# A change to a kernel

A Trainium2 kernel in Tile. Each change is traced through the code before it is run; then its result is given, and at the end why.

## The inputs

From the reference program:

~~~python
D_MODEL = 1024
BATCH = 1
SEQ = 256
DEPTH = 1
CHUNK = 64
Q_BLOCK = 128
D_A = D_MODEL // 2
N_A = 64
H_A = D_A // N_A
LORA_W = max(32, int(round(1.8 * D_A ** 0.5 / 32)) * 32)
LORA_A = max(32, int(round(1.8 * D_A ** 0.5 / 32)) * 32)
LORA_G = max(32, int(round(0.6 * D_A ** 0.8 / 32)) * 32)
LNX_EPS = 64e-5
D_B = D_MODEL // 2
HD_B = 64
H_B = D_B // HD_B
D_FF = ((8 * D_MODEL // 3 + 255) // 256) * 256
RMS_EPS = 1e-6
SHIFT_COLS = 3 * D_A + LORA_W + LORA_A + LORA_G
FOX_COLS = 3 * D_B + H_B
IN_COLS = SHIFT_COLS + FOX_COLS + 2 * D_MODEL
GRID_W = 64
CTX_LEN = 256
RET_HEADS = 4
RET_DK = 256
RET_DV = 512
RET_CHUNK = 128
FOURIER_GROUPS = 4
FOURIER_DG = 256
D_FF_2 = 2816
ROPE_BASE = 10000.0
EPS = 1e-6
N_MOD = 9
RET_QK = RET_HEADS * RET_DK
RET_V = RET_HEADS * RET_DV
FOURIER_W = FOURIER_GROUPS * FOURIER_DG
IN_COLS_2 = 2 * RET_QK + 2 * RET_V + FOURIER_W + 2 * D_MODEL
_drawn_inputs = setup_inputs
def setup_inputs(seed=0):
    out = dict(first_inputs(seed))
    for name, value in second_inputs(seed + 1).items():
        if name != "x":
            out[name + "_2"] = value
    return out
def setup_inputs(seed=0):
    import zlib
    import numpy as np
    out = dict(_drawn_inputs(seed))
    spreads = {}
    factors = {'rwkv_w_up': 8.0,
     'rwkv_a0': 5.093,
     'rwkv_k_k': 4.852,
     'rwkv_k_a': 3.773,
     'rwkv_lnx_g': 4.125,
     'rwkv_lnx_b': 8.0,
     'fox_q_norm': 7.586,
     'fox_k_norm': 8.0,
     'ffn2_norm': 2.987,
     'c_ctx_2': 3.62,
     'b_ada_2': 3.15,
     'norm_ffn1_2': 8.0,
     'norm_mix_2': 8.0,
     'ret_gn_w_2': 25.451,
     'norm_ffn2_2': 30.2,
     'norm_final_2': 8.094}
    for name, (base, spread) in spreads.items():
        noise = np.random.default_rng([zlib.crc32(name.encode()), seed]).standard_normal(out[name].shape)
        drawn = base * np.exp(spread * noise) if base else spread * noise
        out[name] = __import__('jax').numpy.asarray(drawn.astype(out[name].dtype))
    for name, factor in factors.items():
        out[name] = (out[name] * factor).astype(out[name].dtype)
    return out
~~~

## The kernel

This version passes the check below. Parts that the changes do not touch are left out, as marked.

~~~python
import math
from contextlib import ExitStack
from functools import partial
from itertools import chain
import numpy as np
import concourse.bass as bass
import concourse.tile as tile
from concourse import mybir
F32 = mybir.dt.float32
F32R = mybir.dt.float32r
U32 = mybir.dt.uint32
AF = mybir.ActivationFunctionType
ALU = mybir.AluOpType
AX = mybir.AxisListType
P = 128
S = 256
D = 1024
DFF = 2816
EPS = 1e-6
LNX_EPS = 64e-5
H_A, N_A = 8, 64
DECAY_C = math.exp(-0.5)
NEG = -1.0e30
WB = 4
FM = 0
W1, W2, W3 = 0, 0, 0
LV = 0b1010101
FOX = 1
GR = 2
MB = 5
F1 = 0.75
F2 = 0.25
ROWS = {}
# ... lines 34 to 39 left out
NROWS = _r
CONST = {}
# ... lines 42 to 46 left out
NCONST = _c
def _consts():
    t = np.zeros((P, NCONST), np.float64)
    def put(name, a, p0=0):
        c, k = CONST[name]
        assert a.shape[1] == k, (name, a.shape)
        t[p0:p0 + a.shape[0], c:c + k] = a
# ... lines 54 to 70 left out
        c, _ = CONST["diff"]
        t[:, c + n * S:c + (n + 1) * S] = ii - jj
    row = np.repeat(np.arange(4, dtype=np.float32), 64)
    col = np.tile(np.arange(64, dtype=np.float32), 4)
# ... lines 75 to 80 left out
def _dft():
    j = np.arange(256)
    th = 2 * np.pi * ((j[:, None] * j[None, :]) % 256) / 256
    return np.concatenate([np.cos(th), np.sin(th), np.cos(th), -np.sin(th)], 1).astype(np.float32) / np.float32(16)
# ... lines 85 to 98 left out
def prep(inp):
    g = {k: np.ascontiguousarray(np.asarray(v)) for k, v in inp.items()}
    def sq(n):
        return g[n][0] if g[n].ndim == 3 else g[n]
    rows = np.zeros((NROWS, P), np.float32)
    def put(name, v, w=P):
        r, k = ROWS[name]
        v = np.asarray(v).reshape(k, -1)
        rows[r:r + k, :v.shape[1]] = v
# ... lines 108 to 123 left out
    put("qn", np.tile(g["fox_q_norm"][0], 2))
    put("kn", np.tile(g["fox_k_norm"][0], 2))
# ... lines 126 to 135 left out
    out = {
        "x": g["x"][0], "ctx": g["ctx_2"][0], "rows": rows, "cst": _consts(), "dft": _dft(), "msk": _masks(),
        "lora": lora.reshape(P, 1536), "fbias": g["fox_f_bias"], "decays": np.concatenate([g["decay_fwd_2"], g["decay_bwd_2"]], 1),
        "lnx_g": g["rwkv_lnx_g"], "lnx_b": g["rwkv_lnx_b"], "final_norm": g["final_norm"][None], "norm_final": g["norm_final_2"][None],
        "gn_w": g["ret_gn_w_2"], "b_ada": g["b_ada_2"], "w_ada": sq("w_ada_2"),
        "f1w1": sq("ffn1_w1"), "f1w3": sq("ffn1_w3"), "f1w2": sq("ffn1_w2"),
        "f2w1": sq("ffn2_w1"), "f2w3": sq("ffn2_w3"), "f2w2": sq("ffn2_w2"),
        "w_in": win, "rproj": sq("rwkv_proj"), "fproj": sq("fox_proj"), "w_out": sq("w_out"),
        "g1w13": sq("w13_ffn1_2"), "g1w2": sq("w2_ffn1_2"), "g2w13": sq("w13_ffn2_2"), "g2w2": sq("w2_ffn2_2"),
        "qk2": qk, "win2": win2[:, 2048:], "pret": sq("p_ret_2"), "pfour": sq("p_four_2"), "w_out2": sq("w_out_2"),
    }
    return {k: np.ascontiguousarray(v) for k, v in out.items()}
def unit(gen):
    for y in gen:
        if y:
            return
class Kernel:
    def __init__(self, es, tc, A):
        self.tc, self.nc, self.A, self.es = tc, tc.nc, A, es
        pool = lambda **kw: es.enter_context(tc.tile_pool(**kw))
        self.pers = pool(name="pers", bufs=1)
        self.wp = pool(name="wp", bufs=1)
        self.xp = pool(name="xp", bufs=1)
        self.sp = pool(name="sp", bufs=2)
        self.mm = pool(name="mm", bufs=MB, space=bass.MemoryType.PSUM)
        self.sm = pool(name="sm", bufs=8 - MB, space=bass.MemoryType.PSUM)
        self.filler = None
        self.midway = False
        self.micro = []
        self.credit = 0.0
    def scope(self, name, side=None, bufs=1):
        return self.tc.tile_pool(name=name, bufs=bufs, side=side)
    def acc(self):
        return self.mm.tile([P, 512], F32, tag="mm", name="acc")
    def ps(self):
        return self.sm.tile([P, 512], F32, tag="sm", name="ps")
    def dump(self, name, ap):
        if "dbg_" + name in self.A:
            self.nc.sync.dma_start(out=self.A["dbg_" + name], in_=ap)
    def copy(self, out, in_, scale=1.0):
        self.nc.scalar.activation(out, in_, AF.Copy, scale=scale)
    def step(self):
        if self.filler is None:
            return 1
        try:
            y = next(self.filler)
        except StopIteration:
            self.filler = None
            y = 1
        self.midway = y == 0
        return y
    def fill(self, n):
        while n > 0 and self.filler is not None:
            n -= self.step()
    def fill_mm(self, n=1):
        for _ in range(n):
            self.step()
    def settle(self):
        while self.midway:
            self.step()
    def run(self, gen, rate=0.0, other=None):
        for y in gen:
            if y == 0 and self.micro:
                self.micro.pop(0)()
            self.credit += rate * y
            while self.credit >= 1.0:
                self.credit -= 1.0
                if other is None:
                    self.fill(1)
                else:
                    unit(other)
    def split(self, hi, lo, src):
        self.copy(hi, src)
        self.nc.vector.tensor_sub(lo, src, hi.bitcast(F32))
    def wraw(self, src, k0, nk, c0, n):
        raw = self.wp.tile([P, 2048], F32, tag="raw", name="raw", bufs=3)
        rv = raw[:, :nk * n].rearrange("p (k c) -> p k c", k=nk)
        self.nc.sync.dma_start(out=rv, in_=src[k0 * P:(k0 + nk) * P, c0:c0 + n].rearrange("(k p) c -> p k c", p=P))
        return rv
    def weights(self, src, k0, nk, c0, n, per):
        raw = self.wraw(src, k0, nk, c0, n).rearrange("p k c -> p (k c)")
        for h in range(0, nk, per):
            m = min(per, nk - h)
            hi = self.wp.tile([P, 1024], F32R, tag="whi", name="whi", bufs=WB)
            lo = self.wp.tile([P, 1024], F32R, tag="wlo", name="wlo", bufs=WB)
            self.split(hi[:, :m * n], lo[:, :m * n], raw[:, h * n:(h + m) * n])
            yield [(k0 + h + i, hi[:, i * n:(i + 1) * n], lo[:, i * n:(i + 1) * n]) for i in range(m)]
    @staticmethod
    def plan(nk, n):
        per = max(1, 1024 // n)
        if n > 256:
            per = min(per, 2)
        return min(nk, 2 * per), min(nk, per)
    def mm3(self, acc, xh, xl, wh, wl, start, stop):
        mm = self.nc.tensor.matmul
        mm(acc, lhsT=xh, rhs=wh, start=start, stop=False)
        yield 0
        mm(acc, lhsT=xh, rhs=wl, start=False, stop=False)
        yield 0
        mm(acc, lhsT=xl, rhs=wh, start=False, stop=stop)
        yield 0
    def lin(self, accs, X, kx, src, wk0, nk, c0, n, tail=0):
        u, per = self.plan(nk, n)
        held = []
        def mms(part, toks):
            for k, wh, wl in part:
                i = k - wk0
                for t in toks:
                    c = slice(t * P, (t + 1) * P)
                    yield from self.mm3(accs[t][:, :n], X[0][:, kx + i, c], X[1][:, kx + i, c], wh, wl, i == 0, i == nk - 1)
        halves = math.ceil(nk / per)
        done = 0
        for k0 in range(0, nk, u):
            for part in self.weights(src, wk0 + k0, min(u, nk - k0), c0, n, per):
                done += 1
                if done > halves - tail:
                    held.append(part)
                    for _ in mms(part, (0,)):
                        pass
                else:
                    yield from mms(part, (0, 1))
            if not held:
                yield 1
        if held:
            for part in held:
                for _ in mms(part, (1,)):
                    pass
            yield 1
    def linT(self, outs, X, src, c0, n, nk=8, widths=None):
        u, per = self.plan(nk, n)
        mm = self.nc.tensor.matmul
        for k0 in range(0, nk, u):
            for part in self.weights(src, k0, min(u, nk - k0), c0, n, per):
                for f, o in enumerate(outs):
                    w = widths[f] if widths else P
                    f0 = sum(widths[:f]) if widths else f * P
                    first = f % 2 == 0 or widths is not None
                    last = f % 2 == 1 or f == len(outs) - 1 or widths is not None
                    for k, wh, wl in part:
                        a, b = wh[:, f0:f0 + w], wl[:, f0:f0 + w]
                        mm(o[:w], lhsT=a, rhs=X[0][:, k, :], start=k == 0 and first, stop=False)
                        yield 0
                        mm(o[:w], lhsT=a, rhs=X[1][:, k, :], start=False, stop=False)
                        yield 0
                        mm(o[:w], lhsT=b, rhs=X[0][:, k, :], start=False, stop=k == nk - 1 and last)
                        yield 0
            yield 1
    def tsplit(self, src, nb, hi, lo, wcol=None, bcol=None):
        nc = self.nc
        ps = self.ps()
        for i in range(nb):
            nc.tensor.transpose(ps[:, i * P:(i + 1) * P], src[:, i * P:(i + 1) * P], self.ident)
        pv = ps[:, :nb * P].rearrange("p (b t) -> p b t", b=nb)
        if wcol is not None:
            raw = self.sp.tile([P, 4, P], F32, tag="sa", name="nraw", bufs=3)
            nc.vector.tensor_mul(raw[:, :nb], pv, wcol[:, :, None].to_broadcast([P, nb, P]))
            if bcol is not None:
                nc.vector.tensor_add(raw[:, :nb], raw[:, :nb], bcol[:, :, None].to_broadcast([P, nb, P]))
            pv = raw[:, :nb]
        self.split(hi, lo, pv)
    def rstd(self, ss, eps, n=1):
        e = self.sp.tile([P, 16], F32, tag="rs_e", name="rs_e", bufs=4)
        r = self.sp.tile([P, 16], F32, tag="rs_r", name="rs_r", bufs=4)
        self.nc.gpsimd.tensor_scalar_add(e[:, :n], ss, eps)
        self.nc.gpsimd.tensor_tensor(r[:, :n], e[:, :n], self.nhalf[:, :n], ALU.pow)
        return r[:, :n]
    def rms(self, xt):
        ss = self.sp.tile([P, 1], F32, tag="ss", name="ss", bufs=4)
        xs = self.sp.tile([P, D], F32, tag="xs", name="xs", bufs=2)
        self.nc.scalar.activation(xs, xt, AF.Square, scale=1.0 / 32.0, accum_out=ss)
        return xs, self.rstd(ss, EPS)
    def norm_T(self, xt, X, t, wcol, bcol=None):
        xs, r = self.rms(xt)
        self.nc.vector.tensor_scalar_mul(xs, xt, r)
        for b in range(2):
            c = slice(4 * b, 4 * b + 4)
            self.tsplit(xs[:, b * 512:(b + 1) * 512], 4, X[0][:, c, t * P:(t + 1) * P], X[1][:, c, t * P:(t + 1) * P],
                        wcol[:, c], None if bcol is None else bcol[:, c])
    def xT(self):
        return (self.xp.tile([P, 8, S], F32R, tag="xh", name="xh", bufs=2), self.xp.tile([P, 8, S], F32R, tag="xl", name="xl", bufs=2))
    def ffn(self, hp, X, w1, w3, o3, w2, update, acc, sp):
        nc = self.nc
        k0 = 0
        for cols in ((512, 512), (512, 512), (512, 256)):
            nkt = sum(cols) // P
            hh = hp.tile([P, 8, S], F32R, tag="hh", name="hh")
            hl = hp.tile([P, 8, S], F32R, tag="hl", name="hl")
            kt = 0
            for n in cols:
                c0 = (k0 + kt) * P
                a = [acc(), acc()]
                yield from self.lin(a, X, 0, w1, 0, 8, c0, n)
                sa = []
                for t in range(2):
                    s = sp.tile([P, 512], F32, tag="sa", name="sa", bufs=3 if sp is self.sp else 2)
                    nc.scalar.activation(s[:, :n], a[t][:, :n], AF.Silu)
                    sa.append(s)
                b = [acc(), acc()]
                yield from self.lin(b, X, 0, w3, 0, 8, o3 + c0, n)
                for t in range(2):
                    nc.vector.tensor_mul(sa[t][:, :n], sa[t][:, :n], b[t][:, :n])
                    self.tsplit(sa[t], n // P, hh[:, kt:kt + n // P, t * P:(t + 1) * P], hl[:, kt:kt + n // P, t * P:(t + 1) * P])
                kt += n // P
            update(0, 0, None)
            for j in range(2):
                y = [acc(), acc()]
                yield from self.lin(y, (hh, hl), 0, w2, k0, nkt, j * 512, 512, tail=WB if j and k0 + nkt == DFF // P else 0)
                for t in range(2):
                    update(t, j, y[t])
            k0 += nkt
    def upd_half(self, xt):
        def f(t, j, y):
            if y is None:
                return
            c = xt[:, t, j * 512:(j + 1) * 512]
            self.nc.vector.scalar_tensor_tensor(c, y, 0.5, c, ALU.mult, ALU.add)
        return f
    def upd_gate(self, xt, gate):
        G = []
        def f(t, j, y):
            if y is None:
                if not G:
                    G.append(gate())
                return
            c = xt[:, t, j * 512:(j + 1) * 512]
            m = self.sp.tile([P, 512], F32, tag="sa", name="gy", bufs=3)
            self.nc.vector.tensor_mul(m, y, G[-1][:, j * 512:(j + 1) * 512])
            self.nc.vector.tensor_add(c, c, m)
        return f
    def setup(self):
        nc, A, pers = self.nc, self.A, self.pers
        self.x = pers.tile([P, 2, D], F32, name="x_sb")
        ncp = CONST["diff"][0]
        self.cst = pers.tile([P, ncp], F32, name="cst")
        self.ident = self.C("ident")
        rows = self.sp.tile([P, P], F32, tag="rows", name="rows", bufs=2)
        nc.sync.dma_start(out=self.x[:, 0], in_=A["x"][0:P])
        nc.sync.dma_start(out=rows[:NROWS], in_=A["rows"])
        nc.sync.dma_start(out=self.ident, in_=A["cst"][:, :P])
        nc.sync.dma_start(out=self.x[:, 1], in_=A["x"][P:2 * P])
        self.nhalf = pers.tile([P, 16], F32, name="nhalf")
        nc.gpsimd.memset(self.nhalf, -0.5)
        self.cols = pers.tile([P, NROWS], F32, name="cols")
        ps = self.ps()
        nc.tensor.transpose(ps[:, :NROWS], rows[:NROWS], self.ident[:NROWS, :NROWS])
        nc.vector.tensor_copy(self.cols, ps[:, :NROWS])
        self.mods = pers.tile([P, 2, 72], F32, name="mods")
    def setup_rest(self):
        nc, A, pers = self.nc, self.A, self.pers
        rows2 = self.sp.tile([P, P], F32, tag="rows", name="rows2", bufs=2)
        ncp = CONST["diff"][0]
        nc.gpsimd.dma_start(out=rows2[:72], in_=A["b_ada"].rearrange("a (r c) -> (a r) c", c=P))
        nc.gpsimd.dma_start(out=self.cst[:, P:], in_=A["cst"][:, P:ncp])
        self.bada = pers.tile([P, 72], F32, name="bada")
        ps = self.ps()
        nc.tensor.transpose(ps[:, :72], rows2[:72], self.ident[:72, :72])
        nc.vector.tensor_copy(self.bada, ps[:, :72])
        self.cs = pers.tile([P, 2, 8], F32, name="cs")
        r = ROWS["c"][0]
        nc.scalar.activation(self.cs, self.cols[:, r:r + 16].rearrange("p (w k) -> p w k", w=2), AF.Silu)
        self.fb = pers.tile([P, 8], F32, name="fb")
        nc.gpsimd.dma_start(out=self.fb, in_=A["fbias"].to_broadcast([P, 8]))
        yield 1
    def C(self, name):
        c, k = CONST[name]
        return self.cst[:, c:c + k]
    def R(self, name):
        r, k = ROWS[name]
        return self.cols[:, r:r + k]
    def ada(self, ap, chunks):
        nc = self.nc
        late = []
        for j in chunks:
            both = j < 10
            accs = [ap.tile([P, 512], F32, tag="ada%d" % w, name="ada%d" % w, bufs=3) for w in range(1 + both)]
            for u in range(2):
                raw = self.wraw(self.A["w_ada"], 4 * u, 4, j * 512, 512)
                for i in range(4):
                    for w, acc in enumerate(accs):
                        c = self.cs[:, w, 4 * u + i:4 * u + i + 1]
                        if u == 0 and i == 0:
                            (nc.scalar.mul if w else nc.vector.tensor_scalar_mul)(acc, raw[:, i], c)
                        elif w == 0:
                            nc.vector.scalar_tensor_tensor(acc, raw[:, i], c, acc, ALU.mult, ALU.add)
                        else:
                            t = ap.tile([P, 512], F32, tag="adat", name="adat", bufs=2)
                            nc.scalar.mul(t, raw[:, i], c)
                            nc.gpsimd.tensor_add(acc, acc, t)
                if u == 0:
                    yield 1
            self.micro.extend(late)
            late = self.ada_sums(j, accs)
            yield 1
        self.micro.extend(late)
    def ada_sums(self, j, accs):
        nc, n = self.nc, len(accs)
        ps = []
        def sum_of(w, b):
            if not ps:
                ps.append(self.ps())
            nc.tensor.matmul(ps[0][:, w * 4 + b:w * 4 + b + 1], lhsT=accs[w][:, b * P:(b + 1) * P], rhs=self.C("ones")[:, 0:1], start=True, stop=True)
        def finish():
            nc.vector.tensor_add(self.mods[:, 0:n, 4 * j:4 * j + 4], ps[0][:, :4 * n].rearrange("p (w b) -> p w b", w=n),
                                 self.bada[:, None, 4 * j:4 * j + 4].to_broadcast([P, n, 4]))
        return [partial(sum_of, w, b) for w in range(n) for b in range(4)] + [finish]
    def modcols(self, norm, i, w):
        sc = self.mods[:, w, (3 * i + 1) * 8:(3 * i + 2) * 8]
        sh = self.mods[:, w, 3 * i * 8:(3 * i + 1) * 8]
        ws = self.sp.tile([P, 8], F32, tag="ws", name="ws", bufs=4)
        self.nc.vector.scalar_tensor_tensor(ws, sc, 1.0, self.R(norm), ALU.add, ALU.mult)
        return ws, sh
    def gate(self, i, w, scale):
        nc = self.nc
        G = self.sp.tile([P, D], F32, tag="G", name="G", bufs=1)
        for h in range(2):
            ps = self.ps()
            for b in range(4):
                dg = self.sp.tile([P, P], F32, tag="dg", name="dg", bufs=2)
                k = (3 * i + 2) * 8 + 4 * h + b
                nc.vector.tensor_scalar_mul(dg, self.ident, self.mods[:, w, k:k + 1])
                nc.tensor.matmul(ps[:, b * P:(b + 1) * P], lhsT=self.C("ones"), rhs=dg, start=True, stop=True)
            self.copy(G[:, h * 512:(h + 1) * 512], ps, scale=scale)
        return G
    def context_ffn(self, cp):
        nc, A = self.nc, self.A
        for t in range(2):
            nc.gpsimd.dma_start(out=self.ctx[:, t], in_=A["ctx"][t * P:(t + 1) * P])
        X = self.xT()
        while self.micro:
            self.micro.pop(0)()
        m = self.modcols("n_ffn1_2", 0, 1)
        for t in range(2):
            self.norm_T(self.ctx[:, t], X, t, *m)
        yield 1
        yield from self.ffn(cp, X, A["g1w13"], A["g1w13"], DFF, A["g1w2"], self.upd_gate(self.ctx, lambda: self.gate(0, 1, 0.5)), self.acc, cp)
    def context_kv(self, keep):
        nc, A = self.nc, self.A
        X = self.xT()
        m = self.modcols("n_mix_2", 1, 1)
        for t in range(2):
            self.norm_T(self.ctx[:, t], X, t, *m)
        yield 1
        for h in range(4):
            a = self.acc()
            yield from self.linT([a[:, :S], a[:, S:]], X, A["qk2"], h * 512 + S, S)
            self.copy(keep["kc"][:, 2 * h:2 * h + 2, :].rearrange("p a b -> p (a b)"), a)
        for h in range(4):
            a = [self.acc(), self.acc()]
            yield from self.lin(a, X, 0, A["win2"], 0, 8, h * 512, 512)
            for t in range(2):
                self.split(keep["vh"][:, t, h * 512:(h + 1) * 512], keep["vl"][:, t, h * 512:(h + 1) * 512], a[t])
    def fox(self, fp, X, OT):
        nc = self.nc
        pf = fp.tile([P, 2, 1544], F32, name="pf")
        for j in range(4):
            a = [self.acc(), self.acc()]
            yield from self.lin(a, X, 0, self.A["w_in"], 0, 8, 1696 + j * 386, 386)
            for t in range(2):
                self.copy(pf[:, t, j * 386:(j + 1) * 386], a[t][:, :386])
        z = fp.tile([P, 2, 8], F32, name="fz")
        na = fp.tile([P, 2, 8], F32, name="fna")
        nc.vector.tensor_add(z, pf[:, :, 1536:1544], self.fb[:, None, :].to_broadcast([P, 2, 8]))
        nc.vector.scalar_tensor_tensor(na, z, -1.0, z, ALU.mult, ALU.min)
        nc.scalar.activation(na, na, AF.Exp)
        nc.scalar.activation(na, na, AF.Ln, bias=1.0)
        nc.vector.tensor_scalar_min(z, z, 0.0)
        nc.vector.tensor_sub(z, z, na)
        tri, ones, tri_ones = self.C("tri"), self.C("ones"), self.cst[:, CONST["tri"][0]:CONST["tri"][0] + 256]
        ct = fp.tile([P, 2, 8], F32, name="ct")
        cT = fp.tile([8, S], F32, name="cT")
        ps = self.ps()
        nc.tensor.matmul(ps[:, 0:8], lhsT=tri, rhs=z[:, 0], start=True, stop=True)
        nc.tensor.matmul(ps[:, 8:16], lhsT=tri, rhs=z[:, 1], start=True, stop=False)
        nc.tensor.matmul(ps[:, 8:16], lhsT=ones, rhs=z[:, 0], start=False, stop=True)
        nc.vector.tensor_copy(ct.rearrange("p t h -> p (t h)"), ps[:, :16])
        ps = self.ps()
        nc.tensor.matmul(ps[:8, :S], lhsT=z[:, 0], rhs=tri_ones, start=True, stop=False)
        nc.tensor.matmul(ps[:8, P:S], lhsT=z[:, 1], rhs=tri, start=False, stop=True)
        self.copy(cT, ps[:8, :S], scale=-1.0)
        qk = fp.tile([P, 1], F32, name="qk")
        nc.vector.scalar_tensor_tensor(qk, self.R("qn"), 0.125, self.R("kn"), ALU.mult, ALU.mult)
        qT = fp.tile([P, 4, S], F32, name="qT")
        kT = fp.tile([P, 4, S], F32, name="kT")
        for t in range(2):
            sq = self.sp.tile([P, D], F32, tag="xs", name="fsq", bufs=2)
            nc.scalar.activation(sq, pf[:, t, :D], AF.Square, scale=0.125)
            ss = self.sp.tile([P, 16], F32, tag="ss", name="fss", bufs=4)
            nc.vector.tensor_reduce(ss, sq.rearrange("p (h d) -> p h d", h=16), AX.X, ALU.add)
            r = self.rstd(ss, EPS, 16)
            pv = pf[:, t, :D].rearrange("p (h d) -> p h d", h=16)
            nc.vector.tensor_mul(pv, pv, r[:, :, None].to_broadcast([P, 16, 64]))
            for o, w in ((kT, None), (qT, qk)):
                c0 = 512 if w is None else 0
                ps = self.ps()
                for b in range(4):
                    nc.tensor.transpose(ps[:, b * P:(b + 1) * P], pf[:, t, c0 + b * P:c0 + (b + 1) * P], self.ident)
                dst, src = o[:, :, t * P:(t + 1) * P], ps.rearrange("p (b t) -> p b t", b=4)
                if w is None:
# ... lines 534 to 536 left out
        o = fp.tile([P, 2, 512], F32, name="fo")
        fm = self.C("fmask")
        for h in range(8):
# ... lines 540 to 542 left out
            selh = self.ident[:8, h:h + 1].to_broadcast([8, P])
            for i, (c0, n) in enumerate(((0, P), (P, S))):
                nc.tensor.matmul(ps[:, c0:c0 + n], lhsT=q[:, i * P:(i + 1) * P], rhs=k[:, :n], start=True, stop=False)
                nc.tensor.matmul(ps[:, c0:c0 + n], lhsT=selh, rhs=cT[:, :n], start=False, stop=True)
            pr = fp.tile([P, 384], F32, tag="fpr", name="fpr", bufs=2)
            st = fp.tile([P, 4], F32, tag="fst", name="fst", bufs=2)
            for i, (c0, n) in enumerate(((0, P), (P, S))):
                c = slice(c0, c0 + n)
                nc.vector.scalar_tensor_tensor(pr[:, c], ps[:, c], ct[:, i, h:h + 1], fm[:, c], ALU.add, ALU.add)
                nc.vector.tensor_reduce(st[:, i:i + 1], pr[:, c], AX.X, ALU.max, negate=True)
# ... lines 553 to 557 left out
            pT = fp.tile([P, 384], F32, tag="fpT", name="fpT", bufs=2)
# ... lines 559 to 567 left out
        for t in range(2):
            self.tsplit(o[:, t], 4, OT[0][:, :, t * P:(t + 1) * P], OT[1][:, :, t * P:(t + 1) * P])
        yield 1
    def rwkv_lora(self, mp, X):
        nc, A = self.nc, self.A
        lora = mp.tile([P, 3, 512], F32, name="lora")
        nc.gpsimd.dma_start(out=lora, in_=A["lora"].rearrange("p (a b) -> p a b", a=3))
        a = [self.acc()[:, :S], self.acc()[:, :S]]
        yield from self.linT(a, X, A["w_in"], 1536, 160, widths=[64, 96])
        twa = mp.tile([65, S], F32, name="twa")
        sg = mp.tile([96, S], F32, name="sg")
        nc.gpsimd.memset(twa[64:65], 1.0)
        omu = mp.tile([P, 14], F32, name="omu")
# ... lines 581 to 587 left out
    def shift(self, o, u, mu):
        nc = self.nc
        nc.gpsimd.memset(o[:, 0:1], 0.0)
        nc.scalar.activation(o[:, 1:S], u[:, 0:S - 1], AF.Identity, scale=mu[0])
        nc.vector.scalar_tensor_tensor(o, u, mu[1], o, ALU.mult, ALU.add)
    def rwkv(self, rp, X, lora, twa, omu, V, Y, bon):
        nc, A = self.nc, self.A
        mm = nc.tensor.matmul
        msk = rp.tile([P, 1280], mybir.dt.uint8, name="msk")
        for c in range(0, 1280, 640):
            raw = self.sp.tile([P, D], F32, tag="xs", name="mraw", bufs=2)
            nc.gpsimd.dma_start(out=raw[:, :640], in_=A["msk"][:, c:c + 640])
            nc.gpsimd.tensor_copy(msk[:, c:c + 640], raw[:, :640])
        G = rp.tile([P, 4, 2, S], F32, name="G")
        L = rp.tile([P, 4, P], F32, name="L")
        Xi = rp.tile([P, 4, P], F32, name="Xi")
        Yi = rp.tile([P, 4, P], F32, name="Yi")
        Pm = rp.tile([P, 4, P], F32, name="Pm")
        Sb = rp.tile([P, P], F32, name="Sb")
# ... lines 607 to 609 left out
        for p in range(4):
            a, av = self.acc(), self.acc()
            u = [a[:, :S], a[:, S:], av[:, :S]]
            self.settle()
            yield from self.linT(u, X, A["w_in"], p * 384, 384)
            pr, pk, pv = (rp.tile([P, S], F32, name=n) for n in ("pr", "pk", "pv"))
            for i, o in enumerate((pr, pk, pv)):
                self.shift(o, u[i], [m[:, 4 * i + p:4 * i + p + 1] for m in (self.R("mu_rkv"), omu)])
            col = lambda n: self.R(n)[:, p:p + 1]
            sgm = rp.tile([P, 2, P], F32, name="sgm")
            ag = rp.tile([P, S], F32, name="ag")
# ... lines 621 to 627 left out
            kk = rp.tile([P, S], F32, name="kk")
            sq = rp.tile([P, S], F32, name="sq")
# ... lines 630 to 634 left out
            ss = self.sp.tile([P, 4], F32, tag="ss", name="kss", bufs=4)
            nc.vector.tensor_scalar_max(ss, ps[:, :4], 1e-24)
            rn = self.sp.tile([P, 4], F32, tag="rs_r", name="krn", bufs=4)
# ... lines 638 to 647 left out
            E = rp.tile([P, 2, 130], F32, name="E")
            En = rp.tile([P, 2, P], F32, name="En")
            nc.scalar.activation(E, cum[:, :, :130], AF.Exp)
            nc.scalar.activation(En, cum[:, :, 1:129], AF.Exp, scale=-1.0)
            sc = rp.tile([P, 1], F32, name="sc")
            nc.vector.tensor_mul(sc, E[:, 0, 128:129], E[:, 1, 129:130])
            c2 = lambda ap: ap.rearrange("p (c t) -> p c t", c=2)
            AR = rp.tile([P, 2, 2, P], F32, name="AR")
            BK = rp.tile([P, 2, S], F32, name="BK")
# ... lines 657 to 671 left out
            BT = rp.tile([P, 2, P], F32, name="BT")
# ... lines 673 to 675 left out
            for e in range(2):
                r = slice(e * 64, (e + 1) * 64)
                ps = self.ps()
                for c in range(2):
                    mm(ps[:, c * P:(c + 1) * P], lhsT=AR[r, c, 0], rhs=BK[r, 0, c * P:(c + 1) * P], start=True, stop=True)
                nc.vector.copy_predicated(L.rearrange("p (c e) t -> p c e t", e=2)[:, :, e], msk[:, None, 2 * P:3 * P].to_broadcast([P, 2, P]), ps[:, :S].rearrange("p (c t) -> p c t", c=2))
            for m in range(4):
                c, e = divmod(m, 2)
                r = slice(e * 64, (e + 1) * 64)
                ps = self.ps()
                for i in range(2):
# ... lines 687 to 692 left out
            for lv in range(7):
                m = 1 << lv
                right = lambda t: t.rearrange("p a (b w m) -> p a b w m", w=2, m=m)[:, :, :, 1, :]
                left = lambda t: t.rearrange("p a (b w m) -> p a b w m", w=2, m=m)[:, :, :, 0, :]
                blk = lambda t: t.rearrange("p (a b m) -> p a b m", a=4, m=m)
                o = 384 + lv * 128
                my, mx = (msk[:, o + 64 * i:o + 64 * (i + 1)].rearrange("p (b m) -> p b m", m=m)[:, None].to_broadcast([P, 4, 64 // m, m]) for i in range(2))
# ... lines 700 to 723 left out
            for c in range(2):
                Z = rp.tile([P, P], F32, name="Z")
                U = rp.tile([P, P], F32, name="U")
                hd = [(e, 2 * c + e, slice(e * 64, (e + 1) * 64), V[:, c, p * P + e * 64:p * P + (e + 1) * 64]) for e in range(2)]
                ps = self.ps()
                if c:
# ... lines 730 to 746 left out
                if c == 0:
# ... lines 748 to 750 left out
                    for e in range(2):
                        r = slice(e * 64, (e + 1) * 64)
                        nc.vector.tensor_scalar_mul(Sb[r, r], ps[r, r], sc[r])
            yield 1
    def rwkv_out(self, fp, lora, sg, V, Y, bon, YT):
        nc, A = self.nc, self.A
        lg = fp.tile([P, 512], F32, name="lg")
        lb = fp.tile([P, 512], F32, name="lb")
        nc.gpsimd.dma_start(out=lg, in_=A["lnx_g"].to_broadcast([P, 512]))
        nc.gpsimd.dma_start(out=lb, in_=A["lnx_b"].to_broadcast([P, 512]))
        for t in range(2):
            y = Y[:, t].rearrange("p (h d) -> p h d", h=8)
            hb = lambda ap: ap[:, :, None].to_broadcast([P, 8, 64])
            s = self.sp.tile([P, 8], F32, tag="ss", name="ys", bufs=4)
            nc.vector.tensor_reduce(s, y, AX.X, ALU.add)
            nc.vector.tensor_scalar_mul(s, s, -1.0 / 64)
            nc.vector.tensor_add(y, y, hb(s))
            sq = self.sp.tile([P, 512], F32, tag="xs", name="ysq", bufs=2)
            nc.scalar.activation(sq, Y[:, t], AF.Square, scale=0.125)
            s2 = self.sp.tile([P, 8], F32, tag="ss", name="ys2", bufs=4)
# ... lines 771 to 780 left out
            nc.vector.tensor_mul(Y[:, t], Y[:, t], ps)
            self.tsplit(Y[:, t], 4, YT[0][:, :, t * P:(t + 1) * P], YT[1][:, :, t * P:(t + 1) * P])
            self.fill(1)
        yield 1
    def mix1_out(self, fp, X, YT, OT):
        nc, A = self.nc, self.A
        M = fp.tile([P, 2, D], F32, name="M")
        self.settle()
        for j in range(2):
            for n, (Z, proj) in enumerate(((OT, "fproj"), (YT, "rproj"))):
                a = [self.acc(), self.acc()]
                yield from self.lin(a, X, 0, A["w_in"], 0, 8, 3240 + (1 - n) * D + j * 512, 512)
                gs = []
                for t in range(2):
                    s = self.sp.tile([P, 512], F32, tag="sa", name="gs", bufs=3)
                    nc.scalar.activation(s, a[t], AF.Sigmoid)
                    gs.append(s)
                a = [self.acc(), self.acc()]
                yield from self.lin(a, Z, 0, A[proj], 0, 4, j * 512, 512)
                for t in range(2):
                    m = M[:, t, j * 512:(j + 1) * 512]
# ... lines 802 to 806 left out
        X = self.xT()
        for t in range(2):
            for j in range(2):
                c = slice(4 * j, 4 * j + 4)
                self.tsplit(M[:, t, j * 512:(j + 1) * 512], 4, X[0][:, c, t * P:(t + 1) * P], X[1][:, c, t * P:(t + 1) * P])
        self.fill(2)
        for j in range(2):
            y = [self.acc(), self.acc()]
            yield from self.lin(y, X, 0, A["w_out"], 0, 8, j * 512, 512, tail=WB * j)
            for t in range(2):
                c = self.x[:, t, j * 512:(j + 1) * 512]
                nc.vector.tensor_add(c, c, y[t])
        yield 1
    def mixer1(self):
        X = self.xT()
# ... lines 822 to 824 left out
        with self.scope("mx") as mp:
            OT = (mp.tile([P, 4, S], F32R, name="oh"), mp.tile([P, 4, S], F32R, name="ol"))
            V = mp.tile([P, 2, 512], F32, name="V")
            Y = mp.tile([P, 2, 512], F32, name="Y")
            bon = mp.tile([P, 2, 8], F32, name="bon")
# ... lines 830 to 834 left out
            with self.scope("mo") as fp:
                YT = (fp.tile([P, 4, S], F32R, name="yh"), fp.tile([P, 4, S], F32R, name="yl"))
# ... lines 837 to 839 left out
    def retention(self, rp, X, keep, r):
        nc, A = self.nc, self.A
        mm = nc.tensor.matmul
        c0, c1 = CONST["diff"][0], CONST["cos"][0]
        diff = rp.tile([P, 512], F32, name="diff")
        nc.gpsimd.dma_start(out=diff, in_=A["cst"][:, c0:c1])
        trig = self.sp.tile([P, D], F32, tag="G", name="trig", bufs=1)
        nc.gpsimd.dma_start(out=trig[:, :768], in_=A["cst"][:, c1:])
        two = lambda ap: ap.rearrange("p (a b) -> p a b", a=2)
        lg = rp.tile([P, 8], F32, name="lg2")
        l2 = rp.tile([P, 8], F32, name="l2")
# ... lines 851 to 856 left out
        ng = rp.tile([P, 8], F32, name="ng")
        lw = rp.tile([P, 8], F32, name="lw")
        nc.vector.tensor_scalar_mul(ng, lg, -1.0)
        nc.vector.tensor_scalar_mul(lw, lg, 256.0)
        def project_out(h, RT):
            for j in range(2):
                y = [self.acc(), self.acc()]
                yield from self.lin(y, RT, 0, A["pret"], 4 * h, 4, j * 512, 512)
                for t in range(2):
                    c = r[:, t, j * 512:(j + 1) * 512]
                    if h == 0:
                        self.copy(c, y[t])
                    else:
                        nc.vector.tensor_add(c, c, y[t])
        pending = None
        for h in range(4):
            dec = self.sp.tile([P, D], F32, tag="xs", name="dec", bufs=2)
            d, e = dec[:, :512], dec[:, 512:]
            f, b, nb = lg[:, h:h + 1], lg[:, 4 + h:5 + h], ng[:, 4 + h:5 + h]
            t = self.sp.tile([P, 512], F32, tag="sa", name="dt", bufs=3)
# ... lines 877 to 883 left out
            t = self.sp.tile([P, 512], F32, tag="sa", name="dt2", bufs=3)
# ... lines 885 to 887 left out
            a = [self.acc(), self.acc()]
            yield from self.linT([a[0][:, :S], a[0][:, S:], a[1][:, :S], a[1][:, S:]], X, A["qk2"], h * 512, 512)
            rot = []
            for i, n in enumerate(("rq", "rk")):
                o = rp.tile([P, 2, S], F32, name=n)
                for j, op in ((0, ALU.subtract), (1, ALU.add)):
                    t = self.sp.tile([P, 512], F32, tag="sa", name="rt", bufs=3)
# ... lines 895 to 899 left out
            a = [self.acc(), self.acc()]
            yield from self.lin(a, X, 0, A["win2"], 0, 8, h * 512, 512)
            vh, vl = rp.tile([P, 2, 512], F32R, name="vh"), rp.tile([P, 2, 512], F32R, name="vl")
            for t in range(2):
                self.split(vh[:, t], vl[:, t], a[t])
            ph, pl = rp.tile([P, 4, S], F32R, name="ph"), rp.tile([P, 4, S], F32R, name="pl")
            kc = keep["kc"][:, 2 * h:2 * h + 2]
            for g, (kk, dc) in enumerate(((rot[1], d), (kc, e))):
# ... lines 908 to 911 left out
                t = self.sp.tile([P, 512], F32, tag="sa", name="pt", bufs=3)
                nc.vector.scalar_tensor_tensor(t, ps, 1.0 / 16, dc, ALU.mult, ALU.mult)
                self.split(ph[:, 2 * g:2 * g + 2], pl[:, 2 * g:2 * g + 2], two(t))
            a = [self.acc(), self.acc()]
            yield from self.lin(a, X, 0, A["win2"], 0, 8, 2048 + h * 512, 512)
            gw = rp.tile([P, 512], F32, name="gw")
            nc.gpsimd.dma_start(out=gw, in_=A["gn_w"][:, h * 512:(h + 1) * 512].to_broadcast([P, 512]))
            RT = (rp.tile([P, 4, S], F32R, name="rh"), rp.tile([P, 4, S], F32R, name="rl"))
            vc = [keep[n][:, :, h * 512:(h + 1) * 512] for n in ("vh", "vl")]
            sgs = []
            for t in range(2):
                sg = rp.tile([P, 512], F32, tag="sg", name="sg", bufs=2)
                nc.scalar.activation(sg, a[t], AF.Silu)
                nc.vector.tensor_mul(sg, sg, gw)
                sgs.append(sg)
            for t in range(2):
                o = self.acc()
                for j in range(4):
                    w = (vh[:, j], vl[:, j]) if j < 2 else (vc[0][:, j - 2], vc[1][:, j - 2])
                    c = slice(t * P, (t + 1) * P)
                    yield from self.mm3(o, ph[:, j, c], pl[:, j, c], *w, j == 0, j == 3)
                st = self.sp.tile([P, 6], F32, tag="bst", name="bst", bufs=2)
                mv = self.sp.tile([P, 2], F32, tag="bmv", name="bmv", bufs=2)
# ... lines 935 to 937 left out
                on = self.sp.tile([P, 512], F32, tag="sa", name="on", bufs=3)
                nc.vector.tensor_scalar(on, o, mv[:, 0:1], rs, ALU.subtract, ALU.mult)
                nc.vector.tensor_mul(on, on, sgs[t])
                self.tsplit(on, 4, RT[0][:, :, t * P:(t + 1) * P], RT[1][:, :, t * P:(t + 1) * P])
            pending = (h, RT)
            yield 1
        a = [self.acc(), self.acc()]
        yield from self.lin(a, X, 0, A["win2"], 0, 8, 4096, 512)
        yield from project_out(*pending)
        return a
    def fourier(self, fp, X, FT, first):
        nc, A = self.nc, self.A
        for q in range(2):
            if q == 0:
                a = first
            else:
                a = [self.acc(), self.acc()]
                yield from self.lin(a, X, 0, A["win2"], 0, 8, 4096 + q * 512, 512)
            fh, fl = fp.tile([P, 2, 512], F32R, name="fh"), fp.tile([P, 2, 512], F32R, name="fl")
            for t in range(2):
                self.split(fh[:, t], fl[:, t], a[t])
            (cs, cn), = [list(self.weights(A["dft"], 0, 2, 0, 512, 2)) + list(self.weights(A["dft"], 0, 2, 512, 512, 2))]
            gh, gl = fp.tile([P, 4, 512], F32R, name="gh"), fp.tile([P, 4, 512], F32R, name="gl")
            for f in range(4):
                acc = self.acc()
                for t, wh, wl in cs:
                    yield from self.mm3(acc, fh[:, t, f * P:(f + 1) * P], fl[:, t, f * P:(f + 1) * P], wh, wl, t == 0, t == 1)
                self.split(gh[:, f], gl[:, f], acc)
            for g in range(2):
                acc = self.acc()
                for d in range(2):
                    for part in range(2):
                        for k, wh, wl in cn:
                            o = acc[:, d * S:(d + 1) * S]
                            w = slice(part * S + d * P, part * S + (d + 1) * P)
                            m = slice(part * S, (part + 1) * S)
                            yield from self.mm3(o, wh[:, w], wl[:, w], gh[:, 2 * g + k, m], gl[:, 2 * g + k, m], part == 0 and k == 0, part == 1 and k == 1)
                b = 4 * q + 2 * g
                self.split(FT[0][:, b:b + 2], FT[1][:, b:b + 2], acc.rearrange("p (d t) -> p d t", d=2))
            yield 1
    def mix2_out(self, fp, X, FT, r):
        nc, A = self.nc, self.A
        for j in range(2):
            gs = {}
            for n, c0 in ((0, 5120), (1, 6144)):
                a = [self.acc(), self.acc()]
                yield from self.lin(a, X, 0, A["win2"], 0, 8, c0 + j * 512, 512)
                for t in range(2):
                    s = fp.tile([P, 512], F32, tag="sg", name="gs", bufs=2)
# ... lines 987 to 991 left out
            a = [self.acc(), self.acc()]
            yield from self.lin(a, FT, 0, A["pfour"], 0, 8, j * 512, 512)
            for t in range(2):
                c = r[:, t, j * 512:(j + 1) * 512]
                nc.vector.tensor_mul(gs[t], gs[t], a[t])
                nc.vector.tensor_add(c, c, gs[t])
        X = self.xT()
        for t in range(2):
            for j in range(2):
                c = slice(4 * j, 4 * j + 4)
                self.tsplit(r[:, t, j * 512:(j + 1) * 512], 4, X[0][:, c, t * P:(t + 1) * P], X[1][:, c, t * P:(t + 1) * P])
        yield 1
        upd = self.upd_gate(self.x, lambda: self.gate(1, 0, 1.0))
        upd(0, 0, None)
        for j in range(2):
            y = [self.acc(), self.acc()]
            yield from self.lin(y, X, 0, A["w_out2"], 0, 8, j * 512, 512, tail=WB * j)
            for t in range(2):
                upd(t, j, y[t])
        yield 1
    def mixer2(self, keep, kscope):
        X = self.xT()
# ... lines 1014 to 1017 left out
        with self.scope("mr") as mp:
            r = mp.tile([P, 2, D], F32, name="r")
# ... lines 1020 to 1022 left out
            with self.scope("ft") as fp:
                FT = (fp.tile([P, 8, S], F32R, name="fth"), fp.tile([P, 8, S], F32R, name="ftl"))
                yield from self.fourier(fp, X, FT, first)
                yield from self.mix2_out(fp, X, FT, r)
    def final(self, norm, out=None):
        nc = self.nc
        w = self.sp.tile([P, D], F32, tag="G", name="fn", bufs=1)
        nc.gpsimd.dma_start(out=w, in_=self.A[norm].to_broadcast([P, D]))
        for t in range(2):
            xt = self.x[:, t]
            xs, rs = self.rms(xt)
            nc.vector.scalar_tensor_tensor(xt if out is None else xs, xt, rs, w, ALU.mult, ALU.mult)
            if out is not None:
                nc.sync.dma_start(out=out[t * P:(t + 1) * P], in_=xs)
    def block_ffn(self, norm, w1, w3, o3, w2, mod=None, pre=0):
        X = self.xT()
        m = (self.R(norm),) if mod is None else self.modcols(norm, mod, 0)
        for t in range(2):
            self.norm_T(self.x[:, t], X, t, *m)
        self.fill(pre)
        upd = self.upd_half(self.x) if mod is None else self.upd_gate(self.x, lambda: self.gate(mod, 0, 0.5))
        A = self.A
        with self.scope("ffn") as fp:
            yield from self.ffn(fp, X, A[w1], A[w3], o3, A[w2], upd, self.acc, self.sp)
    def whole(self, out):
        self.setup()
        right = ExitStack()
        cx = right.enter_context(self.scope("cx", side="right"))
        self.ctx = cx.tile([P, 2, D], F32, name="ctx_sb")
# ... lines 1052 to 1062 left out
        keep = dict(kc=self.ctx.rearrange("p a (b c) -> p (a b) c", c=S), vh=kp.tile([P, 2, 2048], F32R, name="vch"), vl=kp.tile([P, 2, 2048], F32R, name="vcl"))
# ... lines 1064 to 1071 left out
        for _ in ad:
# ... lines 1073 to 1082 left out
OUT = "out_0_dram"
def kernel(**inputs):
    import concourse.bacc as bacc
    from concourse.bass_utils import run_bass_kernel_spmd
    arrays = {"in_" + k + "_dram": v for k, v in prep(inputs).items()}
    nc = bacc.Bacc("TRN2", target_bir_lowering=False, num_devices=1)
    A = {k[3:-5]: nc.dram_tensor(k, v.shape, mybir.dt.from_np(v.dtype), kind="ExternalInput").ap() for k, v in arrays.items()}
    out = nc.dram_tensor(OUT, (S, D), F32, kind="ExternalOutput").ap()
    with tile.TileContext(nc) as tc:
        with ExitStack() as es:
            Kernel(es, tc, A).whole(out)
    r = run_bass_kernel_spmd(nc, [arrays], core_ids=[0])
    return r.results[0][OUT].reshape(1, S, D)
~~~

## The check

Each version is built for the chip and then run in the instruction-level simulator with its race detector on. The run must end, and the outputs must be finite and agree with the reference within bounds. A version can fail by a data race, a semaphore race, a deadlock, NaN or inf, wrong values, a read of memory that it has not written, or a refusal by the build. The simulator fills memory that was never written with NaN and refuses most reads of bytes that still belong to an earlier tile. Tile gives a tile its slot at its first write; tiles of one tag take their slots in the order in which the code first writes them, while other ready work may be reordered; a deadlock over slots is found when the kernel is built.

## Change 1, to the kernel above

~~~diff
--- before.py
+++ after.py
@@ -323,18 +323,21 @@
             kt = 0
             for n in cols:
                 c0 = (k0 + kt) * P
-                a = [acc(), acc()]
-                yield from self.lin(a, X, 0, w1, 0, 8, c0, n)
+                banks = n // S
+                a = [acc() for _ in range(banks)]
+                halves = lambda a: [o[:, i * S:(i + 1) * S] for o in a for i in range(2)]
+                yield from self.linT(halves(a), X, w1, c0, n)
                 sa = []
-                for t in range(2):
+                for i in range(banks):
                     s = sp.tile([P, 512], F32, tag="sa", name="sa", bufs=3 if sp is self.sp else 2)
-                    nc.scalar.activation(s[:, :n], a[t][:, :n], AF.Silu)
+                    nc.scalar.activation(s, a[i], AF.Silu)
                     sa.append(s)
-                b = [acc(), acc()]
-                yield from self.lin(b, X, 0, w3, 0, 8, o3 + c0, n)
-                for t in range(2):
-                    nc.vector.tensor_mul(sa[t][:, :n], sa[t][:, :n], b[t][:, :n])
-                    self.tsplit(sa[t], n // P, hh[:, kt:kt + n // P, t * P:(t + 1) * P], hl[:, kt:kt + n // P, t * P:(t + 1) * P])
+                b = [acc() for _ in range(banks)]
+                yield from self.linT(halves(b), X, w3, o3 + c0, n)
+                for i in range(banks):
+                    nc.vector.tensor_mul(sa[i], sa[i], b[i])
+                    c = slice(kt + 2 * i, kt + 2 * i + 2)
+                    self.split(hh[:, c], hl[:, c], sa[i].rearrange("p (f t) -> p f t", f=2))
                 kt += n // P
             update(0, 0, None)
             for j in range(2):
~~~

### Trace

1. The diff has a single hunk, in `ffn`.
   - `banks = n // S` replaces the fixed pair of accumulators: 2 for n=512, 1 for n=256.
   - `halves` views each PSUM bank as two 256-column halves.
   - The w1 product goes through `linT` instead of `lin`.
   - Silu covers whole `[P, 512]` banks into tag "sa".
   - The w3 product goes through `linT` at `o3 + c0`.
   - The multiply covers whole banks, and `tsplit` (transposes through tag "sm") gives way to a direct `split` into `hh[:, c]`, `hl[:, c]`.

2. Names and shapes. `linT(self, outs, X, src, c0, n, nk=8, widths=None)` receives `halves(a)`, X, w1, c0, n, so nk=8 matches the eight k-blocks of `xT`. The lambda's parameter `a` shadows the list only inside itself, and `S` is the module constant 256. For n=512 `outs` has four `[P, 256]` views; for n=256 it has two. `o[:w]` with w=128 keeps all partitions. The new local `c` hides nothing that `ffn` uses.

3. Weights. For n=512 `plan(8, 512)` gives per=2 and u=4, so raw holds 4*512=2048 columns and each whi/wlo 2*512=1024. For n=256 it gives u=8, per=4: raw is 8*256=2048, whi 4*256=1024. All fit their tiles exactly. Inside a part, `f0 = f * P` runs over 0, 128, 256, 384 for n=512 and 0, 128 for n=256, so `wh[:, f0:f0+w]` never leaves its k-block. The DRAM columns read by `wraw` are those read before.

4. Do two accumulation groups in one bank destroy each other? `first = f % 2 == 0` and `start=k == 0 and first`.
   - Bank 0, first part (k=0,1): f=0, k=0 starts, clearing the bank's written-bits and overwriting columns 0..255; its other five matmuls accumulate.
   - Then f=1, k=0 has start=False on columns 256..511. The Trainium skill's PSUM page says that a matmul without `first_mm` overwrites where the bit is clear and adds where it is set, and that a start clears the whole 2 KiB bank. Those bits were cleared by f=0 and no matmul has set them since, so the first product overwrites and the rest add.
   - The page warns about a second start in the bank; there is none, since f=1 and f=3 never start and f=2 starts bank 1 only.
   - A middle part (k=2,3) has start=False throughout. The last (k=6,7) puts stop on f=1 and f=3 at k=7.

   The order of f=0 before f=1 is needed. Both are TensorE matmuls into one tile, emitted in that order, and the PSUM page says that matmuls start and complete in program order. The sharing is sound.

5. Does the product have the orientation that the later code expects? With lhsT a weight block `[128 d, 128 features]` and rhs `X[0][:, k, :]` `[128 d, 256 tokens]`, the result is features on partitions and tokens along the columns. Bank i, half f holds feature block 2i+f. The rearrangement `"p (f t) -> p f t", f=2` turns 512 columns into `[P, 2, 256]`, written to blocks `kt+2i .. kt+2i+1`. For cols (512, 512): kt=0 writes 0..3, kt=4 writes 4..7. For (512, 256): 0..3, then 4..5, nkt=6. `lin(y, (hh, hl), 0, w2, k0, nkt, ...)` reads `X[0][:, i, c]` for exactly those blocks, paired with w2 rows from k0; k0 runs 0, 8, 16, and 16+6=22=DFF/128. Every block is written over both token halves, so nothing unwritten is read.

6. Is the n=256 chunk reading half-written banks? There `banks`=1 and both halves of the one bank are matmul targets, so `nc.scalar.activation(s, a[i], AF.Silu)` reads 512 written columns and fills all of `s`. The old `[:, :n]` slices are not needed.

7. Operand rules. The matmuls take F32R on both sides, as hi/lo pairs: wh·xh, wh·xl, wl·xh, the same three products with roles exchanged. N=256 stays inside one bank. `tensor_mul(sa[i], sa[i], b[i])` has one PSUM input, within the VectorE limit. `split` now reads SBUF, writes the F32R hi on ScalarE, then subtracts `hi.bitcast(F32)` from it on VectorE; Tile tracks both dependencies through the tiles. No GpSimd operand touches PSUM.

8. Slots. "mm" has five: a takes 2, and Silu on them is emitted before b's first matmul; b's reads come before y's first write. An interleaved generator can hold another 2, making 4. "sa" still has at most two live tiles: bufs 3 in `self.sp`, 2 in the context pool. "sm" demand drops. hh and hl have one slot each; their first write comes at the first `split`, after all w2 matmuls of the previous group in code order, so release depends on nothing later.

9. Does the changed yield count break interleaving? `lin` gave 48 zeros and two ones for n=512; `linT` gives 4*8*3=96 zeros and two ones. For n=256 both give one 1. In `run` the credit follows only the ones, so `fill` and `unit(other)` keep their pace, while `micro` empties sooner, which retires the ada accumulators and their "sm" bank earlier. For the filler, a `fill_mm` step would cover half as much of a chunk for n=512, but `FM`, `W1`, `W2` and `W3` are 0, so none is taken. `settle` before `linT` in `rwkv` and in `mix1_out` still runs to a 1. The calls in `whole` that finish the filler are left out and are not guessed at; the printed lines show no fixed step count that must complete it.

10. Forecast. No fault has been found. The riskiest new access is the unstarted matmul on the second half of each bank, and `start=k == 0 and first` with the f order closes it. The remaining doubt is the altered interleaving where lines are left out. A pass is expected.

Verdict before the run: it passes the check (chance of passing: 92 in 100).

### Result

The version passed the check.

## Why change 1 passed

A near version read memory that it had not written, or went out of bounds:

~~~text
RuntimeError: Attempt to read data for sbuf tensor hh_154 (id: 27) accessed memory that's uninitialized
~~~

From that version to this one:

~~~diff
--- before.py
+++ after.py
@@ -324,5 +324,5 @@
             for n in cols:
                 c0 = (k0 + kt) * P
-                banks = n // 512 + (n % 512 > 0)
+                banks = n // S
                 a = [acc() for _ in range(banks)]
                 halves = lambda a: [o[:, i * S:(i + 1) * S] for o in a for i in range(2)]
~~~

`linT` keeps one 256-column result for each 128 weight columns, so n columns need n/128 half banks, or n/256 full ones. The line that keeps this right is `banks = n // S`, with S = 256: two banks and four outputs for n=512, one bank and two outputs for n=256. `linT` loops over `enumerate(outs)`, so it computes only as many feature blocks as it is given. The split then writes `kt+2*i` and `kt+2*i+1` for each bank, which covers the whole step `kt += n // P`.

The near version's `n // 512 + (n % 512 > 0)` gives one bank for both widths. For n=512 it writes two of four blocks: in the first group blocks 0, 1, 4, 5 of `hh`, leaving 2, 3, 6, 7. `lin(y, (hh, hl), 0, w2, k0, nkt, ...)` reads all eight. The message names `hh_154` as uninitialized; the reader is likely the w2 matmul on block 2. That a version fails by a read of memory that it has not written is the check's rule; the block count comes from the code.

Sharing a bank also holds: only even f starts, and the Trainium skill's PSUM page says that a start clears the bank's bits and later unstarted writes overwrite where the bit is clear.

The trace in hindsight. The forecast was right. Step 5 decided it: it matched blocks 0..3, 4..7 and, for the short group, 4..5 against the reads up to nkt, which is the coverage that the near version loses. Step 6 settled the n=256 bank, and step 4 settled the two groups in one bank. Recounted: 2 and 1 banks, 2048 raw columns, 96 against 48 zero yields for n=512. Step 9 left the interleaving in `whole` open because its lines are left out; the pass settles that for the simulator, while a run on a chip is not run.

To carry over. When a product changes from tokens on partitions to features on partitions, recount the accumulators as feature blocks times tokens over the bank width, and check that the blocks written equal the advance of the block index and the range that the next product reads.
